# A change to a kernel

A Trainium2 kernel in raw Bass. Each change is traced through the code before it is run; then its result is given, and at the end why.

## The inputs

From the reference program:

~~~python
D_MODEL = 1024
BATCH = 1
SEQ = 512
DEPTH = 1
CONV_CH = 512
CONV_K = 3
N_HEADS = 8
HEAD_DIM = 64
N_KV = 2
HPG = N_HEADS // N_KV
ATTN_W = N_HEADS * HEAD_DIM
KV_W = N_KV * HEAD_DIM
MIX_W = CONV_CH + ATTN_W
CMP_BLOCK = 32
CMP_STRIDE = 16
CMP_HIDDEN = 256
SEL_BLOCK = 64
SEL_TOP = 16
WINDOW = 512
Q_BLOCK = 64
N_GATES = 3 * N_HEADS
PEER_HEADS = 8
PEER_NKEYS = 128
PEER_EXPERTS = PEER_NKEYS * PEER_NKEYS
PEER_DKEY = 256
PEER_TOPK = 16
PEER_CHUNK = 128
EPS = 1e-6
NEG_INF = -1e30
FORCE = 1e4
COL_SIZES = [CONV_CH, CONV_CH, CONV_CH, ATTN_W, KV_W, KV_W, KV_W, KV_W, KV_W, KV_W, N_GATES]
IN_COLS = sum(COL_SIZES)
SPLIT_POINTS = list(np.cumsum(COL_SIZES)[:-1])
kernel_name = "hybrid_conv_nsa_peer_layer"
_drawn_inputs = setup_inputs
def setup_inputs(seed: int = 0) -> dict:
    key = jax.random.key(seed)
    ks = jax.random.split(key, 20)
    f32 = jnp.float32
    nrm = lambda k, shape, sc: jax.random.normal(k, shape, f32) * sc
    L = DEPTH
    return {
        "x": nrm(ks[0], (BATCH, SEQ, D_MODEL), 1.0),
        "ln1": 1.0 + nrm(ks[1], (L, D_MODEL), 0.02),
        "w_in": nrm(ks[2], (L, D_MODEL, IN_COLS), D_MODEL ** -0.5),
        "conv_w": nrm(ks[3], (L, CONV_K, CONV_CH), CONV_K ** -0.5),
        "cmp_pos_k": nrm(ks[4], (L, CMP_BLOCK, HEAD_DIM), 0.1),
        "cmp_pos_v": nrm(ks[5], (L, CMP_BLOCK, HEAD_DIM), 0.1),
        "cmp_k_w1": nrm(ks[6], (L, CMP_BLOCK * HEAD_DIM, CMP_HIDDEN), (CMP_BLOCK * HEAD_DIM) ** -0.5),
        "cmp_k_w2": nrm(ks[7], (L, CMP_HIDDEN, HEAD_DIM), CMP_HIDDEN ** -0.5),
        "cmp_v_w1": nrm(ks[8], (L, CMP_BLOCK * HEAD_DIM, CMP_HIDDEN), (CMP_BLOCK * HEAD_DIM) ** -0.5),
        "cmp_v_w2": nrm(ks[9], (L, CMP_HIDDEN, HEAD_DIM), CMP_HIDDEN ** -0.5),
        "gn_conv": 1.0 + nrm(ks[10], (L, CONV_CH), 0.02),
        "gn_attn": 1.0 + nrm(ks[11], (L, ATTN_W), 0.02),
        "w_out": nrm(ks[12], (L, MIX_W, D_MODEL), MIX_W ** -0.5),
        "ln2": 1.0 + nrm(ks[13], (L, D_MODEL), 0.02),
        "peer_wq": nrm(ks[14], (L, D_MODEL, PEER_HEADS * PEER_DKEY), D_MODEL ** -0.5),
        "peer_subkeys": nrm(ks[15], (L, PEER_HEADS, 2, PEER_NKEYS, PEER_DKEY // 2), (PEER_DKEY // 2) ** -0.5),
        "peer_u": nrm(ks[16], (L, PEER_EXPERTS, D_MODEL), D_MODEL ** -0.5),
        "peer_v": nrm(ks[17], (L, PEER_EXPERTS, D_MODEL), 0.5),
        "ln_f": 1.0 + nrm(ks[18], (D_MODEL,), 0.02),
    }
def setup_inputs(seed=0):
    import zlib
    import numpy as np
    out = dict(_drawn_inputs(seed))
    spreads = {}
    factors = {'cmp_pos_k': 2.694, 'ln_f': 2.903}
    for name, (base, spread) in spreads.items():
        noise = np.random.default_rng([zlib.crc32(name.encode()), seed]).standard_normal(out[name].shape)
        drawn = base * np.exp(spread * noise) if base else spread * noise
        out[name] = __import__('jax').numpy.asarray(drawn.astype(out[name].dtype))
    for name, factor in factors.items():
        out[name] = (out[name] * factor).astype(out[name].dtype)
    return out
~~~

## The kernel

This version passes the check below. Parts that the changes do not touch are left out, as marked.

~~~python
from contextlib import ExitStack
import numpy as np
import concourse.bass as bass
from concourse import mybir
F32 = mybir.dt.float32
U32 = mybir.dt.uint32
ALU = mybir.AluOpType
ACT = mybir.ActivationFunctionType
AX_X = mybir.AxisListType.X
P = 128
SEQ, D = 512, 1024
TILES = SEQ // P
DC = D // P
HEADS, GROUPS, HD = 8, 2, 64
HPG = HEADS // GROUPS
NB = 32
NCMP = (SEQ - 32) // 16 + 1
LPAIRS = 16
CC = 4
PH = 8
HC = 2 * PH
TOPK = 16
KTOT = PH * TOPK
EPS = 1e-6
NEG = -1e30
GELU_C = float(np.sqrt(2.0 / np.pi))
RING = 8
GRP = 4
GPE = 3
ITERS = KTOT // RING
SLOTS = 4
# ... lines 32 to 35 left out
BRANCH_HEADS = [(b, h) for b in range(2) for h in (0, 4, 1, 5, 2, 6, 3, 7)]
NBH = len(BRANCH_HEADS)
GAPS = 2 * ITERS - 1
def front_plan():
    plan = [{"pe": [], "act": [], "dve": []} for _ in range(GAPS)]
    def put(gap, engine, *step):
        plan[gap][engine].append(step)
    put(0, "pe", "cmp_scores")
    put(1, "dve", "cmp_shift")
    put(1, "act", "cmp_exp")
    put(1, "pe", "cmp_turn")
    put(2, "dve", "cmp_coef")
    put(2, "act", "cmp_turned")
    put(2, "pe", "cmp_values")
    put(3, "dve", "cmp_out")
    pairs = NBH // 2
    for gap in range(3, 3 + pairs + 2):
        two = lambda pair: (2 * pair, 2 * pair + 1) if 0 <= pair < pairs else ()
        for n in two(gap - 4):
            put(gap, "dve", "max", n)
        for n in two(gap - 5):
            put(gap, "act", "turned", n)
            put(gap, "pe", "values", n)
        for n in two(gap - 4):
            put(gap, "act", "exp", n)
            put(gap, "pe", "turn", n)
        for n in two(gap - 3):
            put(gap, "pe", "scores", n)
    put(5 + pairs // 2, "dve", "branch", 0)
    put(12, "pe", "yc", 0)
    put(12, "pe", "yc", 1)
    put(13, "dve", "branch", 1)
    put(13, "dve", "att_norm")
    put(13, "pe", "att_turn")
    put(13, "dve", "add_yc", 0)
    put(13, "dve", "add_yc", 1)
    put(14, "dve", "att_turned")
    put(14, "pe", "ya", 0)
    put(14, "pe", "ya", 1)
    put(15, "dve", "norm2")
    put(15, "pe", "x2_turn")
    put(16, "act", "x2_turned")
    for i, (gap_pq, gap_ps, gap_out) in enumerate(((16, 17, 18), (17, 18, 19), (18, 20, 21), (19, 22, 24))):
        put(gap_ps, "act", "pq_out", i)
        put(gap_out, "act", "ps_out", i)
    for gap, names in ((16, ["pq0"]), (17, ["ps0", "pq1"]), (18, ["ps1", "pq2"]), (20, ["ps2", "pq3"]), (22, ["ps3"])):
        for name in names:
            put(gap, "pe", name[:2], int(name[2]))
    for n in range(3 * PH):
        gap, h = 19 + n // 2, n // 3
        put(gap, "dve", ("keys", "cand", "place")[n % 3], h)
        if n % 3 == 1:
            put(gap, "act", "best_exp", h)
        if n % 3 == 0 and h:
            put(gap, "dve", "gates", h - 1)
    put(GAPS - 1, "dve", "gates", PH - 1)
    return plan
PLAN = front_plan()
def wide_order():
    names = ["kc", "vc", "ks", "kw", "q0", "q1", "q2", "q3", "vs", "vw", "gt", "hidk", "hidv", "h0", "c0", "b0",
             "kcc", "vcc"] + [f"{s}{c}" for c in range(1, CC) for s in "hcb"]
    for t in range(TILES):
        for gap in PLAN:
            for step in gap["pe"]:
                if step[0] == "cmp_scores":
                    names += [("sc", t, 0), ("sc", t, 1)]
                elif step[0] == "cmp_values":
                    names += [("oc", t)]
                elif step[0] in ("scores", "yc", "ya", "pq", "ps"):
                    names += [(step[0], t, step[1])]
    return {name: n for n, name in enumerate(names)}
def turn_order():
    names = [("x", t, i) for t in range(TILES) for i in range(2)]
    for t in range(TILES):
        names += [("pc", t)] + [("p", t, n) for n in range(NBH)] + [("at", t), ("x2", t, 0), ("x2", t, 1)]
    return {name: n for n, name in enumerate(names)}
def layer(nc, A, out):
    WIDE, TURN = wide_order(), turn_order()
    with ExitStack() as ctx:
        def sb(name, shape, dt=F32):
            return ctx.enter_context(nc.sbuf_tensor(name, shape, dt))
        def sem(name):
            return ctx.enter_context(nc.semaphore(name))
        wide = ctx.enter_context(nc.psum_tensor("wide", [P, 2, 512], F32))
        turn = ctx.enter_context(nc.psum_tensor("turn", [P, 2, 512], F32))
        att_ps = ctx.enter_context(nc.psum_tensor("att_ps", [P, 2, 512], F32))
        acc = ctx.enter_context(nc.psum_tensor("acc", [P, 2, 512], F32))
# ... lines 123 to 134 left out
        ident = sb("ident", [P, P])
        causal = sb("causal", [P, P])
        cmask = sb("cmask", [P, TILES, NB])
# ... lines 138 to 140 left out
        mean_col = sb("mean_col", [P, 1])
        ln1 = sb("ln1_sb", [P, DC])
        convw = sb("convw", [P, CC, 3])
        gnc = sb("gnc", [P, CC])
        gna = sb("gna", [P, CC])
        pos = sb("pos", [P, 2, LPAIRS])
        w2k = sb("w2k", [P, 2, P])
        w2v = sb("w2v", [P, 2, HD])
        wg = sb("wg", [P, DC, 24])
        sig = sb("sig", [P, TILES, 3, HEADS])
        kcc = sb("kcc", [P, NB])
        vbd = sb("vbd", [P, GROUPS, HPG, HD])
        stat = sb("stat", [P, 8])
        newton = sb("newton", [P, 3, TILES])
        rstd_c = sb("rstd_c", [P, TILES])
        hx = sb("hx", [P, 2, 2, 62])
        ht = sb("ht", [P, 2, 2, 62])
        hbias = sb("hbias", [P, 2, 2])
        hidk = sb("hidk", [P, 2, GROUPS, NB])
        hidv = sb("hidv", [P, 2, GROUPS, HPG, NB])
        probs = sb("probs", [P, 2, 512])
        probsT = sb("probsT", [P, 2, 512])
        attn = sb("attn", [P, 512])
        atmp = sb("atmp", [P, 512])
        attT = sb("attT", [P, 512])
        xT2 = probs[:, :, :].rearrange("p a b -> p (a b)")
        pq = probsT
        pcs = sb("pcs", [P, GROUPS, HPG, NB])
        pcT = sb("pcT", [P, GROUPS, P])
        cmax = sb("cmax", [P, HEADS])
        csum = sb("csum", [P, HEADS])
        nmax = sb("nmax", [P, NBH])
        sums = sb("sums", [P, 2, HEADS])
        coef = sb("coef", [P, HEADS])
        keys_s = sb("keys_s", [P, 2, 4, P])
        cand = attn[:, 0:TOPK * TOPK].rearrange("p (a b) -> p a b", a=TOPK)
        onehot = atmp[:, :].rearrange("p (c k j) -> p c k j", c=2, k=TOPK)
        sv = sb("sv", [P, 2, TOPK])
        si = sb("si", [P, 2, TOPK], U32)
        sif = sb("sif", [P, 2, TOPK])
        best = sb("best", [P, TOPK])
        bi = sb("bi", [P, TOPK], U32)
# ... lines 183 to 194 left out
        pt3 = sb("pt3", [P, GRP])
        pth = sb("pth", [P, 2, GRP])
        pa = sb("pa", [P, 2, GRP])
        diag = sb("diag", [P, GPE, P])
        flat = ring[:, :, :].rearrange("p a b -> p (a b)")
        xs = flat[:, 0:4096].rearrange("p (t d) -> p t d", t=TILES)
        sq_x = flat[:, 4096:5120]
        xnT = flat[:, 8192:12288].rearrange("p (c s) -> p c s", c=DC)
        kvc = flat[:, 12288:13312].rearrange("p (a s) -> p a s", a=2)
        kv2 = flat[:, 13312:15360].rearrange("p (a g s) -> p a g s", a=2, g=GROUPS)
        zc = flat[:, 0:1040].rearrange("p (a s) -> p a s", a=2)
        chs = flat[:, 1040:2064].rearrange("p (a s) -> p a s", a=2)
        cacc = flat[:, 2064:3088].rearrange("p (a s) -> p a s", a=2)
        sqc = flat[:, 5120:6144].rearrange("p (a s) -> p a s", a=2)
        cout = flat[:, 6144:7168].rearrange("p (a s) -> p a s", a=2)
        params = sem("params")
        ln1_in = sem("ln1_in")
        x_in = [sem(f"x_in{t}") for t in range(TILES)]
# ... lines 213 to 216 left out
        consts = sem("consts")
        wide_full = [sem(f"wide_full{i}") for i in range(2)]
        wide_free = [sem(f"wide_free{i}") for i in range(2)]
        turn_full = [sem(f"turn_full{i}") for i in range(2)]
        turn_free = [sem(f"turn_free{i}") for i in range(2)]
        vorder = sem("vorder")
        xs_ready = sem("xs_ready")
        kv2_in = sem("kv2_in")
        hid_poly = sem("hid_poly")
        hid_tanh = sem("hid_tanh")
        hid_ready = sem("hid_ready")
        conv_ready = sem("conv_ready")
        ssq_done = sem("ssq_done")
        mean_done = sem("mean_done")
# ... lines 231 to 236 left out
        keys_used = sem("keys_used")
# ... lines 238 to 251 left out
        N_PARAMS = 10
        def wait_full(eng, full, use):
            eng.wait_ge(full[use % 2], use // 2 + 1)
        def wait_read(eng, free, use):
            eng.wait_ge(free[use % 2], use // 2 + 1)
        def wait_free(eng, free, use):
            if use >= 2:
                eng.wait_ge(free[use % 2], use // 2)
        block = ctx.enter_context(nc.Block())
        @block.sync
        def _(sp):
            for t in range(TILES):
                sp.dma_start(xs[:, t, :], A["x"][0, t * P:(t + 1) * P, :]).then_inc(x_in[t], 16)
            sp.dma_start(ln1[:], A["ln1"]).then_inc(ln1_in, 16)
            def piece(n, src):
                if n >= SLOTS:
                    sp.wait_ge(stream_used, n - SLOTS + 1)
                sp.dma_start(stream[:, n % SLOTS, :], src).then_inc(streamed[n % SLOTS], 16)
            for n in range(SLOTS):
                piece(n, A["wpack"][n])
            for dst, name in ((pos[:], "pos"), (wg[:], "wg"), (w2k[:], "w2k"), (w2v[:], "w2v"), (convw[:], "convw"),
                              (gnc[:], "gnc"), (gna[:], "gna"), (subk[:], "subk")):
                sp.dma_start(dst, A[name]).then_inc(params, 16)
            sp.dma_start(ln2[:], A["ln2"].to_broadcast([P, D])).then_inc(params, 16)
            sp.dma_start(lnf[:], A["lnf"].to_broadcast([P, D])).then_inc(params, 16)
            for n in range(SLOTS, 9):
                piece(n, A["wpack"][n])
            wait_read(sp, wide_free, WIDE["kc"])
            wait_read(sp, wide_free, WIDE["vc"])
            for a in range(2):
                for g in range(GROUPS):
                    sp.dma_start(kv2[0:HD, a, g, :], kvc[g * HD:(g + 1) * HD, a, :]).then_inc(kv2_in, 16)
                    sp.dma_start(kv2[HD:P, a, g, 0:SEQ - 1], kvc[g * HD:(g + 1) * HD, a, 1:SEQ]).then_inc(kv2_in, 16)
            for n in range(9, N1):
                piece(n, A["wpack"][n])
            sp.dma_start(w_out[:], A["w_out"]).then_inc(w_out_in, 16)
            def store(t):
                sp.wait_ge(out_ready, t + 1)
                sp.dma_start(out[0, t * P:(t + 1) * P, :], xn2[:, t % 2, :]).then_inc(out_done, 16)
            for t in range(TILES):
                if t >= 2:
                    store(t - 2)
                sp.dma_start(xh[:, t % 2, :], A["x"][0, t * P:(t + 1) * P, :]).then_inc(xh_in[t % 2], 16)
                for i in range(HC):
                    piece(N1 + t * HC + i, A["wq"][i])
            for t in range(TILES - 2, TILES):
                store(t)
            sp.wait_ge(out_done, 16 * TILES)
        @block.gpsimd
        def _(pool):
            for z in (ident, causal, cmask, hidk, hidv, vbd):
                nc.gpsimd.memset(z[:], 0.0).then_inc(consts, 1)
            nc.gpsimd.memset(has_c[:], 1.0).then_inc(consts, 1)
            nc.gpsimd.memset(mean_col[:], 1.0 / 512).then_inc(consts, 1)
            nc.gpsimd.iota(iota16i[:], pattern=[[1, TOPK]], base=0, channel_multiplier=0).then_inc(consts, 1)
            pool.wait_ge(consts, 9)
            nc.gpsimd.affine_select(out=ident[:], in_=ident[:], compare_op=ALU.not_equal, fill=1.0, base=0,
                                    pattern=[[-1, P]], channel_multiplier=1).then_inc(consts, 1)
            nc.gpsimd.affine_select(out=causal[:], in_=causal[:], compare_op=ALU.is_ge, fill=NEG, base=0,
                                    pattern=[[-1, P]], channel_multiplier=1).then_inc(consts, 1)
            nc.gpsimd.affine_select(out=cmask[:], in_=cmask[:], compare_op=ALU.is_ge, fill=NEG, base=-31,
                                    pattern=[[P, TILES], [-16, NB]], channel_multiplier=1).then_inc(consts, 1)
            nc.gpsimd.affine_select(out=has_c[:], in_=has_c[:], compare_op=ALU.is_ge, fill=0.0, base=-31,
                                    pattern=[[0, 1]], channel_multiplier=1).then_inc(consts, 1)
            nc.gpsimd.tensor_copy(iota16[:], iota16i[:]).then_inc(consts, 1)
            for t in range(TILES):
                for k in range(KTOT):
                    n = t * KTOT + k
                    if k % TOPK == 0:
                        pool.wait_ge(idx_ready, t * PH + k // TOPK + 1)
                    if n >= RING:
                        group, j = n // GRP - 2, n % GRP
                        if j < GPE:
                            pool.wait_ge(combined, GPE * group + j + 1)
                        else:
                            pool.wait_ge(vcombined, group + 1)
                    nc.gpsimd.indirect_dma_start(
                        out=ring[:, n % RING, :], out_offset=None, in_=A["uv"],
                        in_offset=bass.IndirectOffsetOnAxis(ap=idx[:, t, k:k + 1], axis=0),
                    ).then_inc(landed[n % RING], 16)
        CONSTS = 14
        @block.scalar
        def _(act):
            def evac(name, dst, scale=1.0):
                use = WIDE[name]
                wait_full(act, wide_full, use)
                nc.scalar.activation(dst, wide[:, use % 2, :], ACT.Copy, scale=scale).then_inc(wide_free[use % 2], 1)
            act.wait_ge(consts, CONSTS)
            for a, name in enumerate(("kc", "vc")):
                evac(name, kvc[:, a, :])
            for a, name in enumerate(("ks", "kw")):
                evac(name, kT[:, a, :])
            for j in range(HPG):
                evac(f"q{j}", qT[:, j, :], scale=HD ** -0.5)
            for b, name in enumerate(("vs", "vw")):
                wait_full(act, wide_full, WIDE[name])
                use = WIDE[name]
                nc.scalar.activation(vtok[:, :, b, :], wide[:, use % 2, :].rearrange("p (t c) -> p t c", t=TILES),
                                     ACT.Copy).then_inc(wide_free[use % 2], 1)
            use = WIDE["gt"]
            wait_full(act, wide_full, use)
            nc.scalar.activation(sig[:, :, :, :].rearrange("p t a h -> p (t a h)"), wide[:, use % 2, 0:96], ACT.Exp,
                                 scale=-1.0).then_inc(wide_free[use % 2], 1)
            def hidden_tanh(a):
                act.wait_ge(hid_poly, a + 1)
                nc.scalar.activation(ht[:, a, :, :], ht[:, a, :, :], ACT.Tanh, scale=GELU_C).then_inc(hid_tanh, 1)
            def conv_in(c):
                if c >= 2:
                    wait_read(act, wide_free, WIDE[f"c{c - 2}"])
                evac(f"h{c}", chs[:, c % 2, :])
            def conv_out(c):
                wait_read(act, wide_free, WIDE[f"b{c}"])
                if c >= 2:
                    act.wait_ge(ssq_done, c - 1)
                nc.scalar.activation(sqc[:, c % 2, :], cout[:, c % 2, :], ACT.Square).then_inc(conv_ready, 1)
                nc.scalar.activation(convT[:, c, :], cout[:, c % 2, :], ACT.Copy,
                                     scale=gnc[:, c:c + 1]).then_inc(conv_ready, 1)
            act.wait_ge(params, 16 * N_PARAMS)
            hidden_tanh(0)
# ... lines 371 to 387 left out
            def probs_exp(t, n):
# ... lines 389 to 394 left out
                elif t >= 1:
                    wait_full(act, wide_full, WIDE[("pq", t - 1, 3)])
                nc.scalar.activation(probs[:, n % 2, 0:keys], wide[:, use % 2, 0:keys], ACT.Exp,
                                     bias=nmax[:, n:n + 1], accum_out=sums[:, b, h:h + 1]).then_inc(wide_free[use % 2], 1)
            def probs_turn(t, n):
                keys = (t + 1) * P
# ... lines 401 to 404 left out
                nc.scalar.activation(probsT[:, n % 2, 0:keys], turn[:, use % 2, 0:keys],
                                     ACT.Copy).then_inc(turn_free[use % 2], 1)
            def step(t, name, i=0):
                if name == "cmp_exp":
                    act.wait_ge(cmp_shifted, t + 1)
                    nc.scalar.activation(pcs[:], pcs[:], ACT.Exp).then_inc(cmp_exp, 1)
                elif name == "cmp_turned":
                    use = TURN[("pc", t)]
                    wait_full(act, turn_full, use)
                    nc.scalar.activation(pcT[:, :, :].rearrange("p g q -> p (g q)"), turn[:, use % 2, 0:2 * P],
                                         ACT.Copy).then_inc(turn_free[use % 2], 1)
                elif name == "exp":
                    probs_exp(t, i)
                elif name == "turned":
                    probs_turn(t, i)
                elif name == "x2_turned":
                    for k in range(2):
                        use = TURN[("x2", t, k)]
                        wait_full(act, turn_full, use)
                        nc.scalar.activation(xT2[:, k * 512:(k + 1) * 512], turn[:, use % 2, :],
                                             ACT.Copy).then_inc(turn_free[use % 2], 1)
                elif name == "pq_out":
                    evac(("pq", t, i), pq[:, i % 2, :])
                elif name == "ps_out":
                    m = 4 * t + i
                    if m >= 2:
                        act.wait_ge(keys_used, 2 * (m - 1))
                    evac(("ps", t, i), keys_s[:, i % 2, :, :].rearrange("p a n -> p (a n)"))
                elif name == "best_exp":
                    act.wait_ge(bdiff_ready, t * PH + i + 1)
                    nc.scalar.activation(bexp[:, i % 2, :], bdiff[:], ACT.Exp,
                                         accum_out=bsum[:, i % 2:i % 2 + 1]).then_inc(bexp_ready, 1)
            def group(i, q, first=False):
                act.wait_ge(gelu_step, 10 * i + 5 * q + 3)
                nc.scalar.activation(pth[:, q, :], pt3[:], ACT.Tanh, scale=GELU_C).then_inc(tanh_ready, 1)
                act.wait_ge(gelu_step, 10 * i + 5 * q + 5)
                for j in range(GPE):
                    if not first:
                        act.wait_ge(combined, 2 * GPE * i + GPE * q + j + 1 - GPE)
                    nc.scalar.activation(diag[:, j, :], ident[:], ACT.Copy,
                                         scale=pa[:, q, j:j + 1]).then_inc(diag_ready, 1)
            run_plan("act", step, group, nc.scalar.Fori)
        @block.tensor
        def _(pe):
            held = [False]
            def piece(n):
                pe.wait_ge(streamed[n % SLOTS], 16 * (n // SLOTS + 1))
                return stream[:, n % SLOTS, :]
            def let_go(ins):
                if held[0]:
                    ins.then_inc(stream_used, 1)
                held[0] = False
            def transposes(name, srcs, rows=P):
                use = TURN[name]
                wait_free(pe, turn_free, use)
                for i, s in enumerate(srcs):
                    ins = nc.tensor.transpose(turn[:, use % 2, i * P:(i + 1) * P], s, ident[:])
                ins.then_inc(turn_full[use % 2], 1)
            pe.wait_ge(consts, CONSTS)
            for t in range(TILES):
                pe.wait_ge(xs_ready, t + 1)
                for i in range(2):
                    transposes(("x", t, i), [xs[:, t, (4 * i + c) * P:(4 * i + c + 1) * P] for c in range(4)])
            for i in range(2):
                pe.wait_ge(turn_free[i], TILES)
            def channels(name):
                w = piece(STREAM1.index(name)).rearrange("p (c n) -> p c n", c=DC)
# ... lines 472 to 495 left out
            pe.wait_ge(params, 16 * N_PARAMS)
            tokens("gt", wg, 24)
            def hidden(a):
                name = "kv"[a]
                use = WIDE[f"hid{name}"]
                wait_free(pe, wide_free, use)
                if a == 0:
                    pe.wait_ge(kv2_in, 16 * 8)
                o = wide[:, use % 2, :]
                for m in range(LPAIRS):
                    if m % 4 == 0:
                        w = piece(STREAM1.index(f"w1{name}{m // 4}")).rearrange("p (m n) -> p m n", m=4)
                    for hh in range(2):
                        lhs = w[:, m % 4, hh * P:(hh + 1) * P]
                        blocks = kv2[:, a, :, 2 * m:2 * m + 16 * (NCMP - 1) + 1:16]
                        ins = nc.tensor.matmul(o[:, hh * 64:hh * 64 + 62].rearrange("p (g n) -> p g n", g=2), lhs, blocks,
                                               start=(m == 0 and hh == 0), stop=(m == LPAIRS - 1),
                                               skip_group_check=True)
                        let_go(ins)
                        ins = nc.tensor.matmul(o[:, hh * 64 + 62:hh * 64 + 63], lhs, pos[:, a, m:m + 1],
                                               start=False, stop=(m == LPAIRS - 1), skip_group_check=True)
                    held[0] = m % 4 == 3
                ins.then_inc(wide_full[use % 2], 1)
            hidden(0)
            hidden(1)
            def conv(c):
                for s in "hcb":
                    channels(f"{s}{c}")
# ... lines 524 to 648 left out
            def group(i, q, first=False, start=False, stop=False):
                for j in range(GPE):
                    pe.wait_ge(diag_ready, 2 * GPE * i + GPE * q + j + 1)
                    for half in range(2):
                        ins = nc.tensor.matmul(acc[:, half, :], diag[:, j, :],
                                               ring[:, q * GRP + j, D + half * 512:D + (half + 1) * 512],
                                               start=start and j == 0, stop=stop and j == GPE - 1,
                                               skip_group_check=True)
                    ins.then_inc(combined, 1)
            def edge(i, q):
                start, stop = (i % ITERS, q) == (0, 0), (i % ITERS, q) == (ITERS - 1, 1)
                if start and i:
                    pe.wait_ge(acc_read, 2 * (i // ITERS))
                group(i, q, start=start, stop=stop)
            run_plan("pe", step, group, nc.tensor.Fori, edge)
        @block.vector
        def _(dve):
            v = nc.vector
            count = [0]
            def then(ins):
                count[0] += 1
                ins.then_inc(vorder, 1)
                dve.wait_ge(vorder, count[0])
            def bcast(ap, n):
                return ap.unsqueeze(2).to_broadcast([ap.shape[0], ap.shape[1], n])
            def rstd(dst, mean, last=None):
                n = dst.shape[1]
                x, y, e = (newton[:, k, 0:n] for k in range(3))
                then(v.tensor_scalar(x, mean, EPS, None, ALU.add))
                then(v.tensor_scalar(y.bitcast(U32), x.bitcast(U32), -0.5, float(0x5F3759DF), ALU.mult, ALU.add))
                for step in range(3):
                    then(v.tensor_tensor(e, y, y, ALU.mult))
                    then(v.tensor_tensor(e, e, x, ALU.mult))
                    then(v.tensor_scalar(e, e, -0.5, 1.5, ALU.mult, ALU.add))
                    ins = v.tensor_tensor(dst if step == 2 else y, y, e, ALU.mult)
                    if step == 2 and last is not None:
                        ins.then_inc(last, 1)
                    else:
                        then(ins)
            dve.wait_ge(consts, CONSTS)
            for t in range(TILES):
                dve.wait_ge(x_in[t], 16)
                then(v.tensor_tensor_reduce(sq_x, xs[:, t, :], xs[:, t, :], 1.0 / D, 0.0, ALU.mult, ALU.add,
                                            stat[:, 0:1]))
                rstd(stat[:, 1:2], stat[:, 0:1])
                v.tensor_scalar(xs[:, t, :], xs[:, t, :], stat[:, 1:2], None, ALU.mult).then_inc(xs_ready, 1)
                if t == 0:
                    dve.wait_ge(ln1_in, 16)
                for i in range(2):
                    use = TURN[("x", t, i)]
                    wait_full(dve, turn_full, use)
                    v.tensor_tensor(xnT[:, 4 * i:4 * i + 4, t * P:(t + 1) * P],
                                    turn[:, use % 2, :].rearrange("p (c q) -> p c q", c=4),
                                    bcast(ln1[:, 4 * i:4 * i + 4], P), ALU.mult).then_inc(turn_free[use % 2], 1)
            then(v.memset(zc[:, :, 0:2], 0.0))
            dve.wait_ge(params, 16 * N_PARAMS)
            use = WIDE["gt"]
            wait_read(dve, wide_free, use)
            sg = sig[:, :, :, :].rearrange("p t a h -> p (t a h)")
            then(v.tensor_scalar(sg, sg, 1.0, None, ALU.add))
            then(v.reciprocal(sg, sg))
            def hidden(a):
                use = WIDE["hid" + "kv"[a]]
                wait_full(dve, wide_full, use)
                o = wide[:, use % 2, 0:P].rearrange("p (h n) -> p h n", h=2)
                then(v.tensor_copy(hbias[:, a, :], o[:, :, 62]))
                for hh in range(2):
                    then(v.tensor_scalar(hx[:, a, hh, :], o[:, hh, 0:62], hbias[:, a, hh:hh + 1], None, ALU.add))
                hxa, hta = (z[:, a, :, :].rearrange("p h n -> p (h n)") for z in (hx, ht))
                ins = v.tensor_tensor(hta, hxa, hxa, ALU.mult)
                ins.then_inc(wide_free[use % 2], 1)
                wait_read(dve, wide_free, use)
                then(v.tensor_scalar(hta, hta, 0.044715, 1.0, ALU.mult, ALU.add))
                v.tensor_tensor(hta, hta, hxa, ALU.mult).then_inc(hid_poly, 1)
            def hidden_out(a):
                dve.wait_ge(hid_tanh, a + 1)
                hxa, hta = (z[:, a, :, :].rearrange("p h n -> p (h n)") for z in (hx, ht))
# ... lines 726 to 760 left out
            def branch_out(t, b):
# ... lines 762 to 764 left out
                then(v.tensor_tensor(atmp[:, :].rearrange("p (h d) -> p h d", h=HEADS),
                                     att_ps[:, b, :].rearrange("p (h d) -> p h d", h=HEADS), bcast(coef[:], HD),
                                     ALU.mult))
                v.tensor_tensor(attn[:], attn[:], atmp[:], ALU.add).then_inc(att_free, 1)
                dve.wait_ge(att_free, 2 * t + b + 1)
            def row_max(t, n):
# ... lines 771 to 774 left out
                if n == 0 and t >= 1:
                    wait_read(dve, wide_free, WIDE[("scores", t - 1, NBH - 1)])
                v.tensor_reduce(nmax[:, n:n + 1], wide[:, use % 2, 0:(t + 1) * P], AX_X, ALU.max,
                                negate=True).then_inc(max_ready, 1)
            def top16(src, vals, inds):
                then(v.max(vals[:, 0:8], src))
                then(v.max_index(inds[:, 0:8], vals[:, 0:8], src))
                then(v.match_replace(src, vals[:, 0:8], src, -3.0e38))
                then(v.max(vals[:, 8:16], src))
                then(v.max_index(inds[:, 8:16], vals[:, 8:16], src))
            def keys(t, h):
                wait_read(dve, wide_free, WIDE[("ps", t, h // 2)])
                for c in range(2):
                    top16(keys_s[:, h // 2 % 2, 2 * (h % 2) + c, :], sv[:, c, :], si[:, c, :])
            def candidates(t, h):
                v.tensor_tensor(cand, bcast(sv[:, 0, :], TOPK), sv[:, 1:2, :].to_broadcast([P, TOPK, TOPK]),
                                ALU.add).then_inc(keys_used, 1)
                dve.wait_ge(keys_used, t * PH + h + 1)
                top16(cand.rearrange("p a b -> p (a b)"), best, bi)
                m = t * PH + h
                if m >= 1:
                    dve.wait_ge(bexp_ready, m)
                v.tensor_scalar(bdiff[:], best[:], best[:, 0:1], None, ALU.subtract).then_inc(bdiff_ready, 1)
            def place(t, h):
                then(v.tensor_scalar(bhl[:, 0, :], bi[:], 4, None, ALU.logical_shift_right))
                then(v.tensor_scalar(bhl[:, 1, :], bi[:], 15, None, ALU.bitwise_and))
# ... lines 801 to 808 left out
                v.scalar_tensor_tensor(idx[:, t, h * TOPK:(h + 1) * TOPK], ij[:, 0, :], float(P), ij[:, 1, :],
                                       ALU.mult, ALU.add).then_inc(idx_ready, 1)
            def gates(t, h):
                m = t * PH + h
                dve.wait_ge(bexp_ready, m + 1)
                then(v.reciprocal(brec[:], bsum[:, h % 2:h % 2 + 1]))
                then(v.tensor_scalar(gate[:, m * TOPK:(m + 1) * TOPK], bexp[:, h % 2, :], brec[:], 0.5, ALU.mult,
                                     ALU.mult))
            def step(t, name, i=0):
                xhh = xh[:, t % 2, i * 512:(i + 1) * 512] if i < 2 else None
                if name == "cmp_shift":
                    for g in range(GROUPS):
                        use = WIDE[("sc", t, g)]
                        wait_full(dve, wide_full, use)
                        v.tensor_tensor(pcs[:, g, :, :], wide[:, use % 2, 0:P].rearrange("p (j n) -> p j n", j=HPG),
                                        cmask[:, t:t + 1, :].to_broadcast([P, HPG, NB]),
                                        ALU.add).then_inc(wide_free[use % 2], 1)
                        wait_read(dve, wide_free, use)
                    heads = pcs[:, :, :, :].rearrange("p g j n -> p (g j) n")
# ... lines 828 to 890 left out
            def group(i, q, first=False, t=None):
                xt = xn2[:, t % 2, :]
                for j in range(GRP):
                    s = q * GRP + j
                    dve.wait_ge(landed[s], 16 * i + 16)
                    v.tensor_tensor_reduce(ring[:, s, 0:D], ring[:, s, 0:D], xt, 1.0, 0.0, ALU.mult, ALU.add,
                                           ph[:, q, j:j + 1]).then_inc(h_ready, 1)
                dve.wait_ge(h_ready, 8 * i + 4 * q + 4)
                v.tensor_tensor(pt1[:], ph[:, q, :], ph[:, q, :], ALU.mult).then_inc(gelu_step, 1)
                dve.wait_ge(gelu_step, 10 * i + 5 * q + 1)
                v.tensor_scalar(pt2[:], pt1[:], 0.044715, 1.0, ALU.mult, ALU.add).then_inc(gelu_step, 1)
                dve.wait_ge(gelu_step, 10 * i + 5 * q + 2)
                v.tensor_tensor(pt3[:], pt2[:], ph[:, q, :], ALU.mult).then_inc(gelu_step, 1)
                dve.wait_ge(tanh_ready, 2 * i + q + 1)
                v.scalar_tensor_tensor(pt2[:], pth[:, q, :], 1.0, ph[:, q, :], ALU.add, ALU.mult).then_inc(gelu_step, 1)
                dve.wait_ge(gelu_step, 10 * i + 5 * q + 4)
                v.tensor_tensor(pa[:, q, :], pt2[:], gate[:, bass.ds(i * RING + q * GRP, GRP)],
                                ALU.mult).then_inc(gelu_step, 1)
                dve.wait_ge(gelu_step, 10 * i + 5 * q + 5)
                if not first:
                    dve.wait_ge(vcombined, 2 * i + q)
                v.scalar_tensor_tensor(xh[:, t % 2, :], ring[:, q * GRP + GPE, D:2 * D], pa[:, q, GPE:GPE + 1],
                                       xh[:, t % 2, :], ALU.mult, ALU.add).then_inc(vcombined, 1)
            def finish(t):
                h1 = xh[:, t % 2, :]
                dve.wait_ge(combined, (t + 1) * 2 * ITERS * GPE)
                dve.wait_ge(vcombined, (t + 1) * 2 * ITERS)
                for half in range(2):
                    cols = slice(half * 512, (half + 1) * 512)
                    v.tensor_tensor(xh[:, t % 2, cols], xh[:, t % 2, cols], acc[:, half, :],
                                    ALU.add).then_inc(acc_read, 1)
                dve.wait_ge(acc_read, 2 * (t + 1))
                then(v.tensor_tensor_reduce(xn2[:, t % 2, :], h1, h1, 1.0 / D, 0.0, ALU.mult, ALU.add, stat[:, 2:3]))
                rstd(stat[:, 2:3], stat[:, 2:3])
                v.scalar_tensor_tensor(xn2[:, t % 2, :], h1, stat[:, 2:3], lnf[:], ALU.mult,
                                       ALU.mult).then_inc(out_ready, 1)
            run_plan("dve", step, group, nc.vector.Fori, finish=finish)
def run_plan(engine, step, group, fori, edge=None, finish=None):
    def one(t, i, q):
        if edge is not None and (i % ITERS, q) in ((0, 0), (ITERS - 1, 1)):
            edge(i, q)
        elif finish is not None:
            group(i, q, first=(i + q == 0), t=t)
        else:
            group(i, q, first=(i + q == 0))
    for gap in PLAN:
        for s in gap[engine]:
            step(0, *s)
    for t in range(TILES):
        steps = {g: PLAN[g][engine] for g in range(GAPS)} if t + 1 < TILES else {}
        n = 0
        while n < 2 * ITERS:
            end = n
            while end < 2 * ITERS and not (end > n and steps.get(end - 1)) and not (edge and end == 2 * ITERS - 1):
                end += 1
            iters = (end - n) // 2
            if n % 2 == 0 and iters >= 2 and n > 0:
                with fori(t * ITERS + n // 2, t * ITERS + n // 2 + iters) as i:
                    for q in range(2):
                        group(i, q, **({"t": t} if finish is not None else {}))
                n += 2 * iters
            else:
                one(t, t * ITERS + n // 2, n % 2)
                n += 1
            for s in steps.get(n - 1, []):
                step(t + 1, *s)
        if finish is not None:
            finish(t)
def kernel(x, ln1, w_in, conv_w, cmp_pos_k, cmp_pos_v, cmp_k_w1, cmp_k_w2, cmp_v_w1, cmp_v_w2,
           gn_conv, gn_attn, w_out, ln2, peer_wq, peer_subkeys, peer_u, peer_v, ln_f):
    import concourse.bacc as bacc
    from concourse.bass_utils import run_bass_kernel_spmd
# ... lines 963 to 968 left out
    def rows(w):
        return np.asarray(w).reshape(-1, P, w.shape[1]).transpose(1, 0, 2)
# ... lines 971 to 982 left out
    def columns(a):
        return np.asarray(a).reshape(-1, P).T
# ... lines 985 to 1004 left out
    aps = {name: nc.dram_tensor(name + "_dram", a.shape, mybir.dt.from_np(a.dtype), kind="ExternalInput").ap()
           for name, a in arrays.items()}
    out = nc.dram_tensor("out_dram", (1, SEQ, D), F32, kind="ExternalOutput").ap()
# ... lines 1008 to 1011 left out
~~~

## The check

Each version is built for the chip and then run in the instruction-level simulator with its race detector on. The run must end, and the outputs must be finite and agree with the reference within bounds. A version can fail by a data race, a semaphore race, a deadlock, NaN or inf, wrong values, a read of memory that it has not written, or a refusal by the build. The simulator fills memory that was never written with NaN and refuses most reads of bytes that still belong to an earlier tile.

## Change 1, to the kernel above

~~~diff
--- before.py
+++ after.py
@@ -90,19 +90,36 @@
             put(gap, "dve", "gates", h - 1)
     put(GAPS - 1, "dve", "gates", PH - 1)
     return plan
-PLAN = front_plan()
+def schedule():
+    plan = front_plan()
+    engines = ("pe", "act", "dve")
+    ahead = [{e: [(0, s) for s in gap[e]] for e in engines} for gap in plan[:START]]
+    ahead.append({"pe": [(0, s) for s in plan[START]["pe"] + plan[START + 2]["pe"]],
+                  "act": [(0, ("pq_out", 3)), (0, ("ps_out", 2)), (0, ("ps_out", 3))],
+                  "dve": [(0, ("place", 0)), (0, ("gates", 0))]})
+    done = {("pq_out", 3), ("ps_out", 2), ("ps_out", 3), ("place", 0), ("gates", 0)}
+    inside = [[{e: [] for e in engines} for _ in range(GAPS)] for _ in range(TILES)]
+    for gap in range(START, GAPS):
+        for e in ("act", "dve"):
+            inside[0][gap - START][e] += [(0, s) for s in plan[gap][e] if s not in done]
+    for t in range(TILES - 1):
+        for gap in range(GAPS):
+            for e in engines:
+                inside[t][gap][e] += [(t + 1, s) for s in plan[gap][e]]
+    return ahead, inside
+START = 20
+AHEAD, INSIDE = schedule()
 def wide_order():
     names = ["kc", "vc", "ks", "kw", "q0", "q1", "q2", "q3", "vs", "vw", "gt", "hidk", "hidv", "h0", "c0", "b0",
              "kcc", "vcc"] + [f"{s}{c}" for c in range(1, CC) for s in "hcb"]
-    for t in range(TILES):
-        for gap in PLAN:
-            for step in gap["pe"]:
-                if step[0] == "cmp_scores":
-                    names += [("sc", t, 0), ("sc", t, 1)]
-                elif step[0] == "cmp_values":
-                    names += [("oc", t)]
-                elif step[0] in ("scores", "yc", "ya", "pq", "ps"):
-                    names += [(step[0], t, step[1])]
+    for gap in AHEAD + [gap for tile in INSIDE for gap in tile]:
+        for t, step in gap["pe"]:
+            if step[0] == "cmp_scores":
+                names += [("sc", t, 0), ("sc", t, 1)]
+            elif step[0] == "cmp_values":
+                names += [("oc", t)]
+            elif step[0] in ("scores", "yc", "ya", "pq", "ps"):
+                names += [(step[0], t, step[1])]
     return {name: n for n, name in enumerate(names)}
 def turn_order():
     names = [("x", t, i) for t in range(TILES) for i in range(2)]
@@ -144,20 +161,14 @@
         gnc = sb("gnc", [P, CC])
         gna = sb("gna", [P, CC])
         pos = sb("pos", [P, 2, LPAIRS])
-        w2k = sb("w2k", [P, 2, P])
-        w2v = sb("w2v", [P, 2, HD])
-        wg = sb("wg", [P, DC, 24])
         sig = sb("sig", [P, TILES, 3, HEADS])
         kcc = sb("kcc", [P, NB])
         vbd = sb("vbd", [P, GROUPS, HPG, HD])
         stat = sb("stat", [P, 8])
         newton = sb("newton", [P, 3, TILES])
         rstd_c = sb("rstd_c", [P, TILES])
-        hx = sb("hx", [P, 2, 2, 62])
-        ht = sb("ht", [P, 2, 2, 62])
-        hbias = sb("hbias", [P, 2, 2])
-        hidk = sb("hidk", [P, 2, GROUPS, NB])
-        hidv = sb("hidv", [P, 2, GROUPS, HPG, NB])
+        mean_x = sb("mean_x", [P, TILES])
+        rstd_x = sb("rstd_x", [P, TILES])
         probs = sb("probs", [P, 2, 512])
         probsT = sb("probsT", [P, 2, 512])
         attn = sb("attn", [P, 512])
@@ -172,8 +183,8 @@
         nmax = sb("nmax", [P, NBH])
         sums = sb("sums", [P, 2, HEADS])
         coef = sb("coef", [P, HEADS])
-        keys_s = sb("keys_s", [P, 2, 4, P])
-        cand = attn[:, 0:TOPK * TOPK].rearrange("p (a b) -> p a b", a=TOPK)
+        keys_s = sb("keys_s", [P, 4, 4, P])
+        cand = sb("cand", [P, TOPK, TOPK])
         onehot = atmp[:, :].rearrange("p (c k j) -> p c k j", c=2, k=TOPK)
         sv = sb("sv", [P, 2, TOPK])
         si = sb("si", [P, 2, TOPK], U32)
@@ -198,10 +209,18 @@
         diag = sb("diag", [P, GPE, P])
         flat = ring[:, :, :].rearrange("p a b -> p (a b)")
         xs = flat[:, 0:4096].rearrange("p (t d) -> p t d", t=TILES)
-        sq_x = flat[:, 4096:5120]
+        sq_x = flat[:, 4096:7168].rearrange("p (a d) -> p a d", a=3)
         xnT = flat[:, 8192:12288].rearrange("p (c s) -> p c s", c=DC)
         kvc = flat[:, 12288:13312].rearrange("p (a s) -> p a s", a=2)
         kv2 = flat[:, 13312:15360].rearrange("p (a g s) -> p a g s", a=2, g=GROUPS)
+        kvb = flat[:, 5120:7104].rearrange("p (a m n) -> p a m n", a=2, m=LPAIRS)
+        ht = flat[:, 7168:7416].rearrange("p (a h n) -> p a h n", a=2, h=2)
+        w2k = flat[:, 7424:7680].rearrange("p (h n) -> p h n", h=2)
+        w2v = flat[:, 7680:7808].rearrange("p (h n) -> p h n", h=2)
+        wg = flat[:, 7808:8000].rearrange("p (c n) -> p c n", c=DC)
+        hx = flat[:, 15360:15608].rearrange("p (a h n) -> p a h n", a=2, h=2)
+        hidk = flat[:, 15616:15744].rearrange("p (h g n) -> p h g n", h=2, g=GROUPS)
+        hidv = flat[:, 15744:16256].rearrange("p (h g j n) -> p h g j n", h=2, g=GROUPS, j=HPG)
         zc = flat[:, 0:1040].rearrange("p (a s) -> p a s", a=2)
         chs = flat[:, 1040:2064].rearrange("p (a s) -> p a s", a=2)
         cacc = flat[:, 2064:3088].rearrange("p (a s) -> p a s", a=2)
@@ -220,7 +239,12 @@
         turn_full = [sem(f"turn_full{i}") for i in range(2)]
         turn_free = [sem(f"turn_free{i}") for i in range(2)]
         vorder = sem("vorder")
+        x_squared = sem("x_squared")
+        x_squared2 = sem("x_squared2")
+        rstd_ready = sem("rstd_ready")
         xs_ready = sem("xs_ready")
+        xs_ready2 = sem("xs_ready2")
+        kvb_ready = sem("kvb_ready")
         kv2_in = sem("kv2_in")
         hid_poly = sem("hid_poly")
         hid_tanh = sem("hid_tanh")
@@ -269,7 +293,7 @@
                 sp.dma_start(stream[:, n % SLOTS, :], src).then_inc(streamed[n % SLOTS], 16)
             for n in range(SLOTS):
                 piece(n, A["wpack"][n])
-            for dst, name in ((pos[:], "pos"), (wg[:], "wg"), (w2k[:], "w2k"), (w2v[:], "w2v"), (convw[:], "convw"),
+            for dst, name in ((pos[:], "pos"), (wg, "wg"), (w2k, "w2k"), (w2v, "w2v"), (convw[:], "convw"),
                               (gnc[:], "gnc"), (gna[:], "gna"), (subk[:], "subk")):
                 sp.dma_start(dst, A[name]).then_inc(params, 16)
             sp.dma_start(ln2[:], A["ln2"].to_broadcast([P, D])).then_inc(params, 16)
@@ -299,8 +323,8 @@
             sp.wait_ge(out_done, 16 * TILES)
         @block.gpsimd
         def _(pool):
-            for z in (ident, causal, cmask, hidk, hidv, vbd):
-                nc.gpsimd.memset(z[:], 0.0).then_inc(consts, 1)
+            for z in (ident[:], causal[:], cmask[:], hidk, hidv, vbd[:]):
+                nc.gpsimd.memset(z, 0.0).then_inc(consts, 1)
             nc.gpsimd.memset(has_c[:], 1.0).then_inc(consts, 1)
             nc.gpsimd.memset(mean_col[:], 1.0 / 512).then_inc(consts, 1)
             nc.gpsimd.iota(iota16i[:], pattern=[[1, TOPK]], base=0, channel_multiplier=0).then_inc(consts, 1)
@@ -336,6 +360,15 @@
                 use = WIDE[name]
                 wait_full(act, wide_full, use)
                 nc.scalar.activation(dst, wide[:, use % 2, :], ACT.Copy, scale=scale).then_inc(wide_free[use % 2], 1)
+            for t in (1, 3):
+                act.wait_ge(x_in[t], 16)
+                if t == 3:
+                    act.wait_ge(x_squared2, 1)
+                nc.scalar.activation(sq_x[:, 2, :], xs[:, t, :], ACT.Square, scale=D ** -0.5,
+                                     accum_out=mean_x[:, t:t + 1]).then_inc(x_squared2, 1)
+            act.wait_ge(rstd_ready, 1)
+            for t in (1, 3):
+                nc.scalar.activation(xs[:, t, :], xs[:, t, :], ACT.Copy, scale=rstd_x[:, t:t + 1]).then_inc(xs_ready2, 1)
             act.wait_ge(consts, CONSTS)
             for a, name in enumerate(("kc", "vc")):
                 evac(name, kvc[:, a, :])
@@ -426,10 +459,9 @@
                 elif name == "pq_out":
                     evac(("pq", t, i), pq[:, i % 2, :])
                 elif name == "ps_out":
-                    m = 4 * t + i
-                    if m >= 2:
-                        act.wait_ge(keys_used, 2 * (m - 1))
-                    evac(("ps", t, i), keys_s[:, i % 2, :, :].rearrange("p a n -> p (a n)"))
+                    if t >= 1:
+                        act.wait_ge(keys_used, PH * (t - 1) + 2 * (i + 1))
+                    evac(("ps", t, i), keys_s[:, i, :, :].rearrange("p a n -> p (a n)"))
                 elif name == "best_exp":
                     act.wait_ge(bdiff_ready, t * PH + i + 1)
                     nc.scalar.activation(bexp[:, i % 2, :], bdiff[:], ACT.Exp,
@@ -462,7 +494,7 @@
                 ins.then_inc(turn_full[use % 2], 1)
             pe.wait_ge(consts, CONSTS)
             for t in range(TILES):
-                pe.wait_ge(xs_ready, t + 1)
+                pe.wait_ge(xs_ready if t % 2 == 0 else xs_ready2, t // 2 + 1)
                 for i in range(2):
                     transposes(("x", t, i), [xs[:, t, (4 * i + c) * P:(4 * i + c + 1) * P] for c in range(4)])
             for i in range(2):
@@ -499,21 +531,17 @@
                 name = "kv"[a]
                 use = WIDE[f"hid{name}"]
                 wait_free(pe, wide_free, use)
-                if a == 0:
-                    pe.wait_ge(kv2_in, 16 * 8)
+                pe.wait_ge(kvb_ready, a + 1)
                 o = wide[:, use % 2, :]
                 for m in range(LPAIRS):
                     if m % 4 == 0:
                         w = piece(STREAM1.index(f"w1{name}{m // 4}")).rearrange("p (m n) -> p m n", m=4)
                     for hh in range(2):
                         lhs = w[:, m % 4, hh * P:(hh + 1) * P]
-                        blocks = kv2[:, a, :, 2 * m:2 * m + 16 * (NCMP - 1) + 1:16]
-                        ins = nc.tensor.matmul(o[:, hh * 64:hh * 64 + 62].rearrange("p (g n) -> p g n", g=2), lhs, blocks,
+                        ins = nc.tensor.matmul(o[:, hh * 62:hh * 62 + 62], lhs, kvb[:, a, m, :],
                                                start=(m == 0 and hh == 0), stop=(m == LPAIRS - 1),
                                                skip_group_check=True)
                         let_go(ins)
-                        ins = nc.tensor.matmul(o[:, hh * 64 + 62:hh * 64 + 63], lhs, pos[:, a, m:m + 1],
-                                               start=False, stop=(m == LPAIRS - 1), skip_group_check=True)
                     held[0] = m % 4 == 3
                 ins.then_inc(wide_full[use % 2], 1)
             hidden(0)
@@ -686,14 +714,18 @@
                     else:
                         then(ins)
             dve.wait_ge(consts, CONSTS)
+            for t in (0, 2):
+                dve.wait_ge(x_in[t], 16)
+                v.tensor_tensor_reduce(sq_x[:, t // 2, :], xs[:, t, :], xs[:, t, :], 1.0 / D, 0.0, ALU.mult, ALU.add,
+                                       mean_x[:, t:t + 1]).then_inc(x_squared, 1)
+            dve.wait_ge(x_squared, 2)
+            dve.wait_ge(x_squared2, 2)
+            rstd(rstd_x[:], mean_x[:], rstd_ready)
+            dve.wait_ge(rstd_ready, 1)
+            for t in (0, 2):
+                v.tensor_scalar(xs[:, t, :], xs[:, t, :], rstd_x[:, t:t + 1], None, ALU.mult).then_inc(xs_ready, 1)
+            dve.wait_ge(ln1_in, 16)
             for t in range(TILES):
-                dve.wait_ge(x_in[t], 16)
-                then(v.tensor_tensor_reduce(sq_x, xs[:, t, :], xs[:, t, :], 1.0 / D, 0.0, ALU.mult, ALU.add,
-                                            stat[:, 0:1]))
-                rstd(stat[:, 1:2], stat[:, 0:1])
-                v.tensor_scalar(xs[:, t, :], xs[:, t, :], stat[:, 1:2], None, ALU.mult).then_inc(xs_ready, 1)
-                if t == 0:
-                    dve.wait_ge(ln1_in, 16)
                 for i in range(2):
                     use = TURN[("x", t, i)]
                     wait_full(dve, turn_full, use)
@@ -702,6 +734,16 @@
                                     bcast(ln1[:, 4 * i:4 * i + 4], P), ALU.mult).then_inc(turn_free[use % 2], 1)
             then(v.memset(zc[:, :, 0:2], 0.0))
             dve.wait_ge(params, 16 * N_PARAMS)
+            dve.wait_ge(kv2_in, 16 * 8)
+            for a in range(2):
+                for g in range(GROUPS):
+                    src = kv2[:, a, g, 0:SEQ]
+                    for half in range(2):
+                        n0 = half * 16
+                        pairs = src[:, n0:n0 + 16 * NCMP].rearrange("p (n m r) -> p m n r", n=NCMP, m=8)[:, :, :, 0]
+                        ins = v.tensor_tensor(kvb[:, a, 8 * half:8 * half + 8, g * NCMP:(g + 1) * NCMP], pairs,
+                                              bcast(pos[:, a, 8 * half:8 * half + 8], NCMP), ALU.add)
+                ins.then_inc(kvb_ready, 1)
             use = WIDE["gt"]
             wait_read(dve, wide_free, use)
             sg = sig[:, :, :, :].rearrange("p t a h -> p (t a h)")
@@ -710,13 +752,10 @@
             def hidden(a):
                 use = WIDE["hid" + "kv"[a]]
                 wait_full(dve, wide_full, use)
-                o = wide[:, use % 2, 0:P].rearrange("p (h n) -> p h n", h=2)
-                then(v.tensor_copy(hbias[:, a, :], o[:, :, 62]))
-                for hh in range(2):
-                    then(v.tensor_scalar(hx[:, a, hh, :], o[:, hh, 0:62], hbias[:, a, hh:hh + 1], None, ALU.add))
+                o = wide[:, use % 2, 0:124]
                 hxa, hta = (z[:, a, :, :].rearrange("p h n -> p (h n)") for z in (hx, ht))
-                ins = v.tensor_tensor(hta, hxa, hxa, ALU.mult)
-                ins.then_inc(wide_free[use % 2], 1)
+                then(v.tensor_copy(hxa, o))
+                v.tensor_tensor(hta, hxa, hxa, ALU.mult).then_inc(wide_free[use % 2], 1)
                 wait_read(dve, wide_free, use)
                 then(v.tensor_scalar(hta, hta, 0.044715, 1.0, ALU.mult, ALU.add))
                 v.tensor_tensor(hta, hta, hxa, ALU.mult).then_inc(hid_poly, 1)
@@ -785,12 +824,12 @@
             def keys(t, h):
                 wait_read(dve, wide_free, WIDE[("ps", t, h // 2)])
                 for c in range(2):
-                    top16(keys_s[:, h // 2 % 2, 2 * (h % 2) + c, :], sv[:, c, :], si[:, c, :])
+                    top16(keys_s[:, h // 2, 2 * (h % 2) + c, :], sv[:, c, :], si[:, c, :])
             def candidates(t, h):
-                v.tensor_tensor(cand, bcast(sv[:, 0, :], TOPK), sv[:, 1:2, :].to_broadcast([P, TOPK, TOPK]),
+                v.tensor_tensor(cand[:], bcast(sv[:, 0, :], TOPK), sv[:, 1:2, :].to_broadcast([P, TOPK, TOPK]),
                                 ALU.add).then_inc(keys_used, 1)
                 dve.wait_ge(keys_used, t * PH + h + 1)
-                top16(cand.rearrange("p a b -> p (a b)"), best, bi)
+                top16(cand[:, :, :].rearrange("p a b -> p (a b)"), best, bi)
                 m = t * PH + h
                 if m >= 1:
                     dve.wait_ge(bexp_ready, m)
@@ -933,11 +972,11 @@
             group(i, q, first=(i + q == 0), t=t)
         else:
             group(i, q, first=(i + q == 0))
-    for gap in PLAN:
-        for s in gap[engine]:
-            step(0, *s)
+    for gap in AHEAD:
+        for tile, s in gap[engine]:
+            step(tile, *s)
     for t in range(TILES):
-        steps = {g: PLAN[g][engine] for g in range(GAPS)} if t + 1 < TILES else {}
+        steps = {g: INSIDE[t][g][engine] for g in range(GAPS)}
         n = 0
         while n < 2 * ITERS:
             end = n
@@ -952,8 +991,8 @@
             else:
                 one(t, t * ITERS + n // 2, n % 2)
                 n += 1
-            for s in steps.get(n - 1, []):
-                step(t + 1, *s)
+            for tile, s in steps.get(n - 1, []):
+                step(tile, *s)
         if finish is not None:
             finish(t)
 def kernel(x, ln1, w_in, conv_w, cmp_pos_k, cmp_pos_v, cmp_k_w1, cmp_k_w2, cmp_v_w1, cmp_v_w2,
~~~

### Trace

1. Hunks in order.
- `schedule()`: splits the plan into `AHEAD` (gaps 0 to 19, plus one hand-written entry) and `INSIDE`.
- `wide_order`: walks both, so `WIDE` numbers change.
- Buffers: `w2k`, `w2v`, `wg`, `hx`, `ht`, `hidk` and `hidv` move into the ring's `flat`. `hbias` goes; `mean_x`, `rstd_x` and `kvb` are new. `keys_s` has 4 slots, `cand` its own buffer and `sq_x` 3 slots.
- Semaphores: `x_squared`, `x_squared2`, `rstd_ready`, `xs_ready2`, `kvb_ready`.
- SP and Pool take the moved names as APs.
- ACT squares and scales x tiles 1 and 3. Its `ps_out` has a new wait.
- PE: x wait split; `hidden` reads `kvb`, with no bias column.
- DVE: x norm batched, `kvb` built, `hidden` shortened, `keys`/`cand` indices changed.
- `run_plan`: iterates `AHEAD` and `INSIDE`.

2. Space. Added: 4096 (`keys_s`) + 1024 (`cand`) + 32 = 5152 bytes per partition. Removed: 1024 + 512 + 768 + 992 + 992 + 16 + 512 + 2048 = 6864. The total shrinks.

3. Do the aliases in `flat` (16384 floats) collide while live? `sq_x` is 4096:7168 and `kvb` is 5120:7104 (2·16·62 = 1984). `ht` is 7168:7416, `w2k` 7424:7680, `w2v` 7680:7808, `wg` 7808:8000, and `xnT` starts at 8192. `kv2` ends at 15360, `hx` is 15360:15608, `hidk` 15616:15744, `hidv` 15744:16256. Only `kvb` overlaps others: `sq_x`, `sqc` (5120:6144) and `cout` (6144:7168). The squares end before `dve.wait_ge(x_squared, 2)` and `dve.wait_ge(x_squared2, 2)`, and the DVE writes `kvb` later. PE reads `kvb` before it issues h0, c0 and b0, and matmuls complete in program order, so b0's full signal follows those reads; the exact waits before `cout` are left out. The gathers start at `idx_ready`, which descends from tile 0's first key scores and so from every earlier use of `flat`.

4. x norm. ACT squares tile 1, then waits `x_squared2` >= 1 before it reuses slot 2 for tile 3. Scale D^-0.5 squared gives 1/D, so the sum is the mean. DVE fills columns 0 and 2. `rstd` runs on 4 columns, and `newton` has 4. Its last op increments `rstd_ready`, which both engines wait for. PE tile 0 waits `xs_ready` 1, tile 1 `xs_ready2` 1, tile 2 `xs_ready` 2, tile 3 `xs_ready2` 2. The removed per-tile `x_in` waits reappear on the engine that touches each tile.

5. Is `kvb` indexed properly? NCMP = 31. For half 0 the slice is 0:496, split n=31, m=8, r=2, giving 16n + 2m. For half 1 the start is 16, giving 16 + 16n + 2m = 16n + 2(m+8). The largest index is 510, and the upper partitions of `kv2` are filled for 0:511, so nothing unwritten is read. Adding `pos[:, a, m]` before the product equals the old bias column. The increment sits on the last of four DVE ops, and the Trainium skill's PSUM page calls the VectorE queue strict FIFO. That makes the last op's completion the latest of the four.

6. `hidden` on PE: at m=0, hh=0 starts the bank and writes 0:62. hh=1 without start finds clear bits on 62:124 and overwrites. DVE copies 0:124 to `hx`, the same layout as before. The `kv2_in` wait on DVE needs kc and vc evacuated by ACT, and stream pieces up to 8, none of which need later DVE work. No cycle there.

7. `keys_s` slots: `ps_out(t, i)` for t>=1 waits `keys_used` >= 8(t-1) + 2(i+1). For t=1, i=0 that is 2: both heads 0 and 1 of tile 0 are consumed. The i=3 case asks 8. This is right, and tile 0 needs no wait since every slot is fresh.

8. Now the plan itself, with ITERS = 16, GAPS = 31, START = 20. The loop over `((16, 17, 18), (17, 18, 19), (18, 20, 21), (19, 22, 24))` puts `pq_out` at `gap_ps`:
- i=0: `pq_out` gap 17, `ps_out` gap 18.
- i=1: `pq_out` gap 18, `ps_out` gap 19.
- i=2: `pq_out` gap 20, `ps_out` gap 21.
- i=3: `pq_out` gap 22, `ps_out` gap 24.

PE: pq0 at 16; ps0, pq1 at 17; ps1, pq2 at 18; ps2, pq3 at 20; ps3 at 22.

9. Does `AHEAD` hold every ACT step that its PE steps need? `plan[:START]` ends at gap 19, so it has `pq_out` 0 and 1 and `ps_out` 0 and 1. The extra entry has PE `plan[20] + plan[22]` = ps2, pq3, ps3. For ACT it is written by hand: `("pq_out", 3)`, `("ps_out", 2)`, `("ps_out", 3)`. `("pq_out", 2)` lives in `plan[20]["act"]` and is not listed. It is also not in `done`, so it lands in `inside[0][0]["act"]`, which `run_plan` issues only after the whole of `AHEAD` and the first group of tile 0.

10. Follow the banks. `WIDE` ends the ahead part with pq2 = u, ps2 = u+1, pq3 = u+2, ps3 = u+3. pq2 and pq3 share bank u % 2. ACT, after `ps_out` 1, runs `evac(("pq", 0, 3), ...)`, which waits `wide_full[u % 2] >= (u+2)//2 + 1`. PE has produced only up to pq2 in that bank, a count of u//2 + 1, one short. To produce pq3, PE must find the bank free: `wait_free` for u+2 is `wide_free[u % 2] >= u//2 + 1`, and the increment for use u comes only from `pq_out` 2. PE meets ps2 even before that, and ps2 consumes the `pq` copy that `pq_out` 2 makes. The PE `step` body is left out, but the two-bank protocol (`wait_free` by use, evacuation by `evac`) is printed.

11. Can anything else raise that count? Each `wide` use is read once per its own name, and uses before u are already counted. No other engine evacuates pq2. ACT cannot reach `pq_out` 2, since its instruction stream is in order and stands at `pq_out` 3.

12. The others: DVE gets through keys, candidates, place and gates of head 0, with `ps_out` 0 done. Pool starts gathers on `idx_ready` 1. DVE's first group then waits `tanh_ready` >= 1, which comes from ACT's `group`, behind the same block. SP ends up waiting for `out_ready`. All engines stall.

13. Is there an earlier fault? The x, `kvb` and hidden paths closed above, and nothing printed leaves an unordered access before this point. The stall does not depend on timing, so it is met on every schedule. Forecast: ACT waits at `pq_out` 3 for a bank that PE cannot refill until `pq_out` 2, which is placed behind it in ACT's own stream. The run hangs during tile 0's front, before any output is stored.

Verdict before the run: it deadlocks (chance of passing: 4 in 100).

### Result

The version deadlocked.

~~~text
DeadlockException: Deadlock detected!
simulate(): machine quiescent with 26 timeline(s) still parked — deadlock:
  core 0 I-166: parked on SemWait { wait: SyncWait { sync_type: semaphore, id: 113, ant_name: Some("stream_used"), wait_mode: sem_ge_imm, wait_value: Some(42), wait_reg: None }, receive_overhead_ns: 0 }
  core 0 I-2551: parked on SemWait { wait: SyncWait { sync_type: semaphore, id: 115, ant_name: Some("wide_full0"), wait_mode: sem_ge_imm, wait_value: Some(29), wait_reg: None }, receive_overhead_ns: 8 }
  core 0 I-325: parked on SemWait { wait: SyncWait { sync_type: semaphore, id: 160, ant_name: Some("combined"), wait_mode: sem_ge_imm, wait_value: Some(1), wait_reg: None }, receive_overhead_ns: 8 }
  core 0 I-4666: parked on SemWait { wait: SyncWait { sync_type: semaphore, id: 117, ant_name: Some("wide_free0"), wait_mode: sem_ge_imm, wait_value: Some(28), wait_reg: None }, receive_overhead_ns: 12 }
[cut]
~~~

## Trying a fix

Steps 9 to 11 found this. With 27 names before tile 0's 23 other uses, pq2, ps2, pq3 and ps3 are uses 54 to 57: `wide_full0` >= 29 is ACT at `("pq_out", 3)`, `wide_free0` >= 28 needs pq2's evacuation. `("pq_out", 2)` must come first in the hand-written entry, and enter `done`.

~~~diff
--- before.py
+++ after.py
@@ -96,7 +96,7 @@
     ahead = [{e: [(0, s) for s in gap[e]] for e in engines} for gap in plan[:START]]
     ahead.append({"pe": [(0, s) for s in plan[START]["pe"] + plan[START + 2]["pe"]],
-                  "act": [(0, ("pq_out", 3)), (0, ("ps_out", 2)), (0, ("ps_out", 3))],
+                  "act": [(0, ("pq_out", 2)), (0, ("pq_out", 3)), (0, ("ps_out", 2)), (0, ("ps_out", 3))],
                   "dve": [(0, ("place", 0)), (0, ("gates", 0))]})
-    done = {("pq_out", 3), ("ps_out", 2), ("ps_out", 3), ("place", 0), ("gates", 0)}
+    done = {("pq_out", 2), ("pq_out", 3), ("ps_out", 2), ("ps_out", 3), ("place", 0), ("gates", 0)}
     inside = [[{e: [] for e in engines} for _ in range(GAPS)] for _ in range(TILES)]
     for gap in range(START, GAPS):
~~~

ACT first empties pq2, so PE can run ps2 and pq3; `pq_out` 3 frees pq3's bank, `ps_out` 2 lets PE produce ps3, and `ps_out` 3 ends the chain. The entry in `done` prevents a second evacuation inside tile 0. No buffer or semaphore is added. The remaining risk is a fault in the loops that the stall hid, such as tile 0's late steps beside tile 1's; the printed order of `keys`, `cand`, `best_exp` and `gates` closes, so passing is likely. Chance of passing: 88 in 100.

The patched version passed the check.

The run confirms the cause: listing `("pq_out", 2)` first and adding it to `done` ended the deadlock, and no second fault showed in the check; the patched version was not run on a chip. The two edits were tested together, so neither is proven alone. The patch cures the fault and keeps the whole change.

## Why change 1 failed

The deciding rule is the code's two-bank protocol with each engine's waits in program order: PE may write a bank again only after its last use has been read, here pq2 by ACT, so that read cannot stand behind the read of the bank's next use in ACT's stream. The earlier kernel was protected by its gap order: `pq_out` 2 in gap 20, `pq_out` 3 in gap 22. A chip would hang too (not run): the Trainium skill's page on debugging hangs names unsatisfiable semaphore waits as a cause.

The trace in hindsight. Steps 9 and 10 decided it.

Step 1 is false: "so `WIDE` numbers change". The new walk meets the PE steps in the old order (gaps 20 and 22 hold the last ones, and gap 21 holds none), so every name keeps its number.

Step 11 is false in "Each `wide` use is read once per its own name": `row_max` on DVE and `probs_exp` on ACT both read the scores in `wide`, and only the second increments `wide_free`. The count for pq2 is not affected.

Step 12 is false: "SP ends up waiting for `out_ready`". SP is parked on `stream_used` >= 42, at piece 45.

Step 3 is false: "Only `kvb` overlaps others". `sqc` (5120:6144) and `cout` (6144:7168) also lie inside `sq_x` (4096:7168).

Step 5 leans on the strict FIFO queue to order four DVE writes; the Trainium skill's VectorE page says that the drain after an op is not a data-visibility fence. The patched version keeps that increment and passed, which settles the check, not the chip.

Step 10's claim about ps2's input rests on the left-out PE `step`, and step 3 leaves the waits before `cout` open.

To carry over. When steps of a schedule are regrouped by hand across engines that share a rotation of slots, list every producer use in order and check that each evacuation appears exactly once, in its own engine's stream ahead of every wait that depends on it, directly or through the slot's next use.
